# A change to a kernel

A Trainium2 kernel in raw Bass. Each change is traced through the code before it is run; then its result is given, and at the end why.

## The inputs

From the reference program:

~~~python
D_MODEL = 2048
BATCH = 1
SEQ = 256
DEPTH = 2
N_MIXERS = 2
N_HEADS = 8
HEAD_DIM = 128
V_DIM = 2 * HEAD_DIM
ATTN_WIDTH = N_HEADS * V_DIM
DIFF_QKV_COLS = 2 * N_HEADS * HEAD_DIM * 2 + N_HEADS * V_DIM
SW_GROUPS = ((128, 1), (512, 4), (2048, 16))
N_SW_GROUPS = len(SW_GROUPS)
SW_STEPS = 128
SW_GROUP_COLS = 2 * N_HEADS * HEAD_DIM + N_HEADS * V_DIM
BLOCK = 128
NUM_BUCKETS = 32
MAX_DISTANCE = 2048
D_FF = 5632
CONV_WIDTH = 3
EPS = 1e-6
NEG = -1e30
N_DIFF_LAYERS = (DEPTH + 1) // 2
N_DIL_LAYERS = DEPTH // 2
kernel_name = "hybrid_diffattn_dilated_convffn"
_drawn_inputs = setup_inputs
def setup_inputs(seed: int = 0) -> dict:
    key = jax.random.key(seed)
    ks = jax.random.split(key, 20)
    f32 = jnp.float32
    nrm = lambda k, shape, s: jax.random.normal(k, shape, f32) * s
    gain = lambda k, shape: 1.0 + 0.02 * jax.random.normal(k, shape, f32)
    return {
        "x": jax.random.normal(ks[0], (BATCH, SEQ, D_MODEL), f32),
        "rel_bias": nrm(ks[1], (NUM_BUCKETS, N_HEADS), 0.2),
        "ln_mix": gain(ks[2], (DEPTH, D_MODEL)),
        "ln_ffn": gain(ks[3], (DEPTH, D_MODEL)),
        "a_w_qkv": nrm(ks[4], (N_DIFF_LAYERS, D_MODEL, DIFF_QKV_COLS), D_MODEL ** -0.5),
        "a_q_norm": gain(ks[5], (N_DIFF_LAYERS, HEAD_DIM)),
        "a_k_norm": gain(ks[6], (N_DIFF_LAYERS, HEAD_DIM)),
        "a_lambda": nrm(ks[7], (N_DIFF_LAYERS, 4, HEAD_DIM), 0.1),
        "a_subln": gain(ks[8], (N_DIFF_LAYERS, V_DIM)),
        "a_w_o": nrm(ks[9], (N_DIFF_LAYERS, ATTN_WIDTH, D_MODEL), ATTN_WIDTH ** -0.5),
        "b_w_qkv": nrm(ks[10], (N_DIL_LAYERS, D_MODEL, N_SW_GROUPS * SW_GROUP_COLS), D_MODEL ** -0.5),
        "b_q_norm": gain(ks[11], (N_DIL_LAYERS, N_SW_GROUPS, HEAD_DIM)),
        "b_k_norm": gain(ks[12], (N_DIL_LAYERS, N_SW_GROUPS, HEAD_DIM)),
        "b_w_o": nrm(ks[13], (N_DIL_LAYERS, ATTN_WIDTH, D_MODEL), ATTN_WIDTH ** -0.5),
        "f_w_up": nrm(ks[14], (DEPTH, D_MODEL, 2 * D_FF), D_MODEL ** -0.5),
        "f_conv_w": nrm(ks[15], (DEPTH, CONV_WIDTH, 2 * D_FF), CONV_WIDTH ** -0.5),
        "f_conv_b": nrm(ks[16], (DEPTH, 2 * D_FF), 0.02),
        "f_w_down": nrm(ks[17], (DEPTH, D_FF, D_MODEL), D_FF ** -0.5),
    }
def setup_inputs(seed=0):
    import zlib
    import numpy as np
    out = dict(_drawn_inputs(seed))
    spreads = {}
    factors = {'ln_ffn': 3.289,
     'a_q_norm': 3.63,
     'a_k_norm': 4.001,
     'a_subln': 3.91,
     'b_q_norm': 23.109,
     'b_k_norm': 25.391,
     'f_conv_b': 3.319}
    for name, (base, spread) in spreads.items():
        noise = np.random.default_rng([zlib.crc32(name.encode()), seed]).standard_normal(out[name].shape)
        drawn = base * np.exp(spread * noise) if base else spread * noise
        out[name] = jnp.asarray(drawn.astype(out[name].dtype))
    for name, factor in factors.items():
        out[name] = (out[name] * factor).astype(out[name].dtype)
    return out
~~~

## The kernel

This version passes the check below. Parts that the changes do not touch are left out, as marked.

~~~python
import math
from contextlib import ExitStack, contextmanager
import numpy as np
import concourse.bass as bass
from concourse import mybir
F32 = mybir.dt.float32
F32R = mybir.dt.float32r
I32 = mybir.dt.int32
ALU = mybir.AluOpType
ACT = mybir.ActivationFunctionType
AX = mybir.AxisListType
P = 128
SEQ, D = 256, 2048
M = SEQ // P
KB = D // P
H, HD, VD = 8, 128, 256
F = 5632
FB = F // P
# ... lines 19 to 22 left out
G = len(GROUPS)
MASKED = -1e30
LAM_INIT = 0.8 - 0.6 * math.exp(-0.3 * 0)
W = 2048
SLOTS = 4
LEAD = 2
A_HEAD, B_HEAD, OUT, UP_PAIR, UP_PAIRS, DOWN = 8, 12, 16, 8, FB // 4, FB
A0 = 0
AO0 = A0 + H * A_HEAD
UP0 = (AO0 + OUT, 0)
DN0 = (UP0[0] + UP_PAIR * UP_PAIRS, 0)
B0 = DN0[0] + DOWN
BO0 = B0 + H * B_HEAD
UP0 = (UP0[0], BO0 + OUT)
DN0 = (DN0[0], UP0[1] + UP_PAIR * UP_PAIRS)
END = DN0[1] + DOWN
assert all(x % SLOTS == 0 for x in (AO0, *UP0, *DN0, B0, BO0, A_HEAD, B_HEAD, OUT, UP_PAIR, DOWN))
def loads_of(c):
    if A0 <= c < AO0:
# ... lines 42 to 51 stand in the diff
KINDS = 1 + G
# ... lines 53 to 75 left out
class Chain:
    def __init__(self, engine, sem):
        self.engine, self.sem, self.n, self.offset = engine, sem, 0, 0
    def step(self, instruction):
        instruction.then_inc(self.sem, 1)
        self.n += 1
    def settle(self):
        self.engine.wait_ge(self.sem, self.n + self.offset)
    @contextmanager
    def loop(self, turn, turns, steps):
        start, self.offset = self.n, turn * steps
        yield
        assert self.n - start == steps, (self.n - start, steps)
        self.n, self.offset = start + steps * turns, 0
def trunk(nc, x, rel_bias, ln_mix, ln_ffn, a_w_qkv, a_q_norm, a_k_norm, a_lambda, a_subln, a_w_o,
# ... lines 91 to 94 left out
    with ExitStack() as ctx:
        def sb(name, shape, dt=F32):
            return ctx.enter_context(nc.sbuf_tensor(name, shape, dt))
        def sem(name):
            return ctx.enter_context(nc.semaphore(name))
        w_raw = sb("w_raw", [P, SLOTS, W])
        w_hi = sb("w_hi", [P, SLOTS, W], F32R)
        w_lo = sb("w_lo", [P, SLOTS, W], F32R)
        xT = sb("xT", [P, KB, 2, SEQ], F32R)
        resid = sb("resid", [P, M, D])
        ident = sb("ident", [P, P])
        gains = sb("gains", [P, GAINS])
        conv = sb("conv", [P, 2, 4, 2 * FB])
# ... lines 108 to 114 stand in the diff
            n = int(np.prod(dims))
            assert at + n <= 14848
            v = phase[:, at:at + n]
            if len(dims) == 2:
                v = v.rearrange("p (a b) -> p a b", b=dims[1])
            if len(dims) == 3:
                v = v.rearrange("p (a b c) -> p a b c", b=dims[1], c=dims[2])
            return v
# ... lines 123 to 135 left out
        b_qT = part(3072, G, SEQ)
        b_kT = part(3840, G, SEQ)
        b_v = part(4608, G * M, VD)
        b_lg = part(6144, 1152)
        b_pT = part(7296, 9, P)
        b_sq = part(7296, G * M, 256)
        b_bias = part(8960, G, SEQ)
        b_mask = part(9728, G, SEQ)
# ... lines 144 to 152 stand in the diff
        t_rel = part(6656, H)
        t_lam = part(11776, 4, HD)
        t_gain = part(12288, P)
# ... lines 156 to 158 left out
        r_ss, r_r, r_t = small[:, 8:10], small[:, 10:12], small[:, 12:14]
# ... lines 160 to 164 left out
        x_in = [sem(f"x_in{q}") for q in range(4)]
        (
            ident_in, onehot_in, mask_in, rel_in, lam_in, gain_in, small_gain_in, conv_in
        ) = (sem(n) for n in (
# ... lines 169 to 173 left out
        ) = (sem(n) for n in (
            "pe_setup", "bias_rows_made", "bias_rows_out", "bias_wide_out", "a_row_in", "a_bias_ready",
            "b_mask_in", "gains_ready", "lam_prod", "lam_exp", "lam_ready", "consts_ready"))
# ... lines 177 to 184 stand in the diff
         a_lg_ready, a_nmx, a_probs, a_diff, a_ta, a_aT_ready, a_pv, a_rstd, a_on, a_to, a_oT_act,
         a_oT_dve) = (sem(n) for n in (
# ... lines 187 to 189 left out
        (b_raw_act, b_raw_dve, b_sq_ready, b_qkn, b_vheld, b_tqk, b_qT_ready, b_kT_ready, b_scores, b_row_in, b_bias_ready,
         b_lg_ready, b_nmx, b_exp, b_rden, b_probs, b_tp, b_pT_act, b_pT_dve, b_pv, b_oT_act,
         b_oT_dve) = (sem(n) for n in (
# ... lines 193 to 204 stand in the diff
        def at_least(engine, s, value):
# ... lines 206 to 216 stand in the diff
        def _(sp):
            def load_x(q):
                cols = slice(512 * q, 512 * (q + 1))
                src = x[0].rearrange("(m p) d -> p m d", p=P)[:, :, cols]
                sp.dma_start(resid[:, :, cols], src).then_inc(x_in[q], 16)
            def free_slot(c, more=0):
                at_least(sp, lo_ready, c - SLOTS + 1 + more)
            def load_a_head(c, h, more=0):
                for j in range(A_HEAD):
# ... lines 226 to 230 left out
                    if j < 4:
                        tile = w_raw[:, slot, :].rearrange("p (k c) -> p k c", k=4)
                        for s in range(2):
                            src = rows[:, 2048 * s:2048 * (s + 1)].rearrange("(k p) c -> p k c", p=P)
                            sp.dma_start(tile[:, :, 256 * s:256 * (s + 1)],
                                         src[:, :, bass.ts(h, 256)]).then_inc(w_in[slot], 16)
                    else:
                        src = rows[:, 4096:6144].rearrange("(k p) c -> p k c", p=P)[:, :, bass.ts(h, 256)]
                        dst = w_raw[:, slot, 0:1024].rearrange("p (k c) -> p k c", k=4)
                        sp.dma_start(dst, src).then_inc(w_in[slot], 16)
            def load_b_head(c, h, more=0):
                for j in range(B_HEAD):
# ... lines 243 to 246 left out
                    for at, n, first in ((0, HD, 0), (HD, HD, 1024), (256, VD, 2048)):
                        src = rows[:, first:first + H * n].rearrange("(k p) c -> p k c", p=P)[:, :, bass.ts(h, n)]
                        sp.dma_start(dst[:, :, at:at + n], src).then_inc(w_in[slot], 16)
            def load_out(c, w):
                for j in range(OUT):
                    slot = (c + j) % SLOTS
                    free_slot(c + j)
                    src = w[0, 256 * (j % 8):256 * (j % 8 + 1), 1024 * (j // 8):1024 * (j // 8 + 1)].rearrange(
                        "(k p) c -> p k c", p=P)
                    dst = w_raw[:, slot, :].rearrange("p (k c) -> p k c", k=2)
                    sp.dma_start(dst, src).then_inc(w_in[slot], 16)
            def load_ffn(layer):
                c = UP0[layer]
                with sp.Fori(0, UP_PAIRS) as t:
# ... lines 261 to 271 stand in the diff
                    for j in range(4):
                        slot = (c + j) % SLOTS
                        free_slot(c + j, t * 4)
                        src = rows[:, bass.ts(t, 1), j, :].rearrange("p t c -> p (t c)")
                        sp.dma_start(w_raw[:, slot, :], src).then_inc(w_in[slot], 16)
# ... lines 277 to 285 left out
            for q in range(4):
                sp.wait_ge(r_add, 12 + q + 1)
                sp.dma_start(out[0].rearrange("(m p) d -> p m d", p=P)[:, :, 512 * q:512 * (q + 1)],
                             resid[:, :, 512 * q:512 * (q + 1)]).then_inc(out_done, 16)
            sp.wait_ge(out_done, 64)
# ... lines 291 to 336 left out
        def _(act):
            def split(c, more=0, width=W, rate=RATE):
                if c >= END:
                    return
                slot = c % SLOTS
                act.wait_ge(w_in[slot], landed(c) + more * rate)
                at_least(act, used, c - SLOTS + 1 + more)
                nc.scalar.activation(w_hi[:, slot, 0:width], w_raw[:, slot, 0:width], ACT.Copy).then_inc(hi_ready, 1)
# ... lines 345 to 455 left out
            def split_o(oT, oT_act, oT_dve, hd):
                act.wait_ge(oT_act, hd + 1)
                act.wait_ge(oT_dve, hd + 1)
                nc.scalar.activation(xT[:, 2 * hd:2 * hd + 2, 0, :], oT[:, 2 * hd:2 * hd + 2, :],
                                     ACT.Copy).then_inc(xs_hi, 1)
            def out_proj(c, n, gain, oT, oT_act, oT_dve, attend, steps):
                chunk_used(act, c - 1)
                for j in range(OUT):
# ... lines 464 to 471 left out
                    if j == 7:
                        for q in range(2):
                            act.wait_ge(r_add, 4 * (n - 1) + q + 1)
                            squares(n, q)
# ... lines 476 to 516 stand in the diff
                    for j in range(8):
                        split(c + 4 + j + LEAD, t * 8)
# ... lines 519 to 529 left out
                if layer == 0:
                    take_xT(n, G_MIX + KB, 0)
# ... lines 532 to 541 stand in the diff
                at_least(act, b_tqk, h)
                at_least(act, b_vheld, h)
                if is_turn(h, 0) and g == 0:
                    act.wait_ge(r_rstd, 3)
                nc.scalar.activation(b_raw[:, 2 * g, :], psum[:, b_bank(g, odd), :], ACT.Copy,
                                     scale=r_r[:, 0:1]).then_inc(b_raw_act, 1)
# ... lines 548 to 551 left out
            def b_attend(j, h, steps):
                if j == 0:
                    b_squares(h)
                if j == steps[0]:
                    act.wait_ge(b_tqk, h + 1)
# ... lines 557 to 563 stand in the diff
                    act.wait_ge(b_nmx, h + 1)
                    nc.scalar.activation(b_lg[:, 0:768], b_lg[:, 0:768], ACT.Exp, bias=nmx[:, 1:2],
# ... lines 566 to 570 left out
                    nc.scalar.activation(b_lg[:, 768:1152], b_lg[:, 768:1152], ACT.Copy,
                                         scale=rden[:, 0:1]).then_inc(b_probs, 1)
# ... lines 573 to 584 stand in the diff
                    split(c + j + LEAD, more, W, B_RATE)
                    if is_turn(h, 0):
# ... lines 587 to 595 left out
            act.dma_start(ident[:, :], identity).then_inc(ident_in, 16)
# ... lines 597 to 618 left out
        def _(dve):
            chain = Chain(dve, dve_chain)
            def split(c, more=0, width=W):
                if c >= END:
                    return
                slot = c % SLOTS
                dve.wait_ge(hi_ready, c + 1 + more)
                nc.vector.tensor_tensor(w_lo[:, slot, 0:width], w_raw[:, slot, 0:width], w_hi[:, slot, 0:width],
                                        ALU.subtract).then_inc(lo_ready, 1)
# ... lines 628 to 671 left out
            def add_quarter(q, banks):
                for m in range(M):
                    r = resid[:, m, 512 * q:512 * (q + 1)]
                    ins = nc.vector.tensor_tensor(r, psum[:, banks[m], :], r, ALU.add)
                ins.then_inc(r_add, 1)
# ... lines 677 to 774 left out
            def split_o(oT, hd):
# ... lines 776 to 778 left out
                nc.vector.tensor_tensor(xT[:, k, 1, :], oT[:, k, :], xT[:, k, 0, :], ALU.subtract).then_inc(xs_lo, 1)
            def out_proj(c, n, gain, oT, attend, steps):
                for j in range(OUT):
# ... lines 782 to 789 left out
                    if j in (7, 15):
# ... lines 791 to 852 stand in the diff
                        split(c + 4 + j + LEAD, t * 8)
# ... lines 854 to 862 left out
                for q in range(4):
                    if q < 3:
# ... lines 865 to 883 stand in the diff
                at_least(dve, b_tqk, h)
                at_least(dve, b_vheld, h)
                nc.vector.tensor_scalar(b_raw[:, 2 * g + 1, :], psum[:, b_bank(g, odd) + 1, :], r_r[:, 1:2], None,
                                        ALU.mult).then_inc(b_raw_dve, 1)
            def b_norm(h):
# ... lines 889 to 894 left out
                nc.vector.tensor_tensor(v, v, r, ALU.mult).then_inc(b_qkn, 1)
            def b_attend(j, h, steps):
                if j == 0:
                    b_norm(h)
                if j == steps[0]:
                    dve.wait_ge(b_tqk, h + 1)
# ... lines 901 to 907 stand in the diff
                    dve.wait_ge(b_scores, h + 1)
                    dve.wait_ge(b_bias_ready, h + 1)
# ... lines 910 to 918 stand in the diff
                    dve.wait_ge(b_lg_ready, h + 1)
# ... lines 920 to 922 left out
                    nc.vector.tensor_scalar(nmx[:, 0:2], mx[:, 0:2], -1.0, None, ALU.mult).then_inc(b_nmx, 1)
                    dve.wait_ge(b_exp, h + 1)
                    nc.vector.reciprocal(rden[:, 0:2], den[:, 0:2]).then_inc(b_rden, 1)
# ... lines 926 to 938 stand in the diff
                    if is_turn(h, 0):
                        begin(2, G_MIX + KB, j)
# ... lines 941 to 991 left out
        def _(pe):
            def part_of(ring, slot, at, n):
                return ring[:, slot, at:at + n]
# ... lines 995 to 1070 left out
            def a_head(c, h, more=0):
                for j in range(A_HEAD):
# ... lines 1073 to 1081 left out
                    if is_turn(h, 0) and j < 4:
                        pe.wait_ge(xT_lo, 4 * j + 4)
# ... lines 1084 to 1096 left out
            def out_proj(c, n, first_read, second_read, attend, steps):
                def read(semaphores, count):
                    for semaphore in semaphores:
                        pe.wait_ge(semaphore, count)
                read(*first_read)
                for j in range(OUT):
# ... lines 1103 to 1109 stand in the diff
                    if j in (8, 9):
                        transpose_resid(n, j - 8)
# ... lines 1112 to 1180 stand in the diff
                            block_ready(1 + j // 4, t)
                        down_chunk(layer, c + 4 + j, t * 8, 4 + j)
                for j in range(8):
                    if j % 4 == 0:
                        block_ready(9 + j // 4)
                    down_chunk(layer, c + 36 + j, 0, 4 + j, last=(j == 7))
# ... lines 1187 to 1196 stand in the diff
                    pe.wait_ge(b_qkn, h + 1)
                    at_least(pe, b_oT_act, h)
                    at_least(pe, b_oT_dve, h)
                    for g in range(G):
# ... lines 1201 to 1207 stand in the diff
                    pe.wait_ge(b_qT_ready, h + 1)
# ... lines 1209 to 1217 stand in the diff
                    pe.wait_ge(b_probs, h + 1)
# ... lines 1219 to 1232 stand in the diff
                            both = b_pT[:, 3 * g:3 * g + 2, :].rearrange("p a b -> p (a b)")
# ... lines 1234 to 1239 left out
            def b_head(c, h, odd, more=0):
                for j in range(B_HEAD):
# ... lines 1242 to 1245 left out
                    if is_turn(h, 0) and j < 4:
                        pe.wait_ge(xT_lo, KB * 2 + 4 * j + 4)
# ... lines 1248 to 1303 left out
~~~

## The check

Each version is built for the chip and then run in the instruction-level simulator with its race detector on. The run must end, and the outputs must be finite and agree with the reference within bounds. A version can fail by a data race, a semaphore race, a deadlock, NaN or inf, wrong values, a read of memory that it has not written, or a refusal by the build. The simulator fills memory that was never written with NaN and refuses most reads of bytes that still belong to an earlier tile.

## Change 1, to the kernel above

~~~diff
--- before.py
+++ after.py
@@ -42,10 +42,12 @@
         return 2 if (c - A0) % A_HEAD < 4 else 1
     if B0 <= c < BO0:
         return 3
+    if UP0[0] <= c < DN0[0] or UP0[1] <= c < DN0[1]:
+        return 2
     return 1
 def landed(c):
     return 16 * sum(loads_of(i) for i in range(c % SLOTS, c + 1, SLOTS))
-A_RATE, B_RATE, RATE = 16 * 3 // A_HEAD, 16 * 9 // B_HEAD, 16 // SLOTS
+A_RATE, B_RATE, UP_RATE, RATE = 16 * 3 // A_HEAD, 16 * 9 // B_HEAD, 16 * 2 // SLOTS, 16 // SLOTS
 G_MIX, G_FFN, G_AQ, G_AK, G_BQ, G_BK, G_SUB = 0, 32, 64, 65, 66, 69, 72
 GAINS = 74
 ROW = 384
@@ -108,7 +110,6 @@
         sub_g = sb("sub_g", [P, 2])
         nlam = sb("nlam", [P, 1])
         small = sb("small", [P, 96])
-        rstd_row = sb("rstd_row", [P, SEQ])
         psum = ctx.enter_context(nc.psum_tensor("psum", [P, 8, 512], F32))
         phase = sb("phase", [P, 14848])
         def part(at, *dims):
@@ -144,9 +145,8 @@
         b_row = part(10496, SEQ)
         b_oT = part(10752, KB, SEQ)
         hT = part(0, FB, SEQ)
-        u = part(11264, 4, SEQ + 2)
-        c_gate = part(12296, 4, SEQ)
-        c_val = part(13320, 4, SEQ)
+        u = part(11264, 2 * M, 512)
+        c_gate = part(13312, 4, SEQ)
         t_onehot = part(5632, ROW)
         t_mask = part(6016, 1, SEQ)
         t_rows = part(6272, ROW)
@@ -177,8 +177,7 @@
         w_in = [sem(f"w_in{s}") for s in range(SLOTS)]
         hi_ready, lo_ready, used = sem("w_hi_ready"), sem("w_lo_ready"), sem("w_used")
         dve_chain = sem("dve_chain")
-        r_add, r_sq, r_rstd, rstd_ps, rstd_row_ready = (sem(n) for n in (
-            "r_add", "r_sq", "r_rstd", "rstd_ps", "rstd_row_ready"))
+        r_add, r_sq, r_rstd = (sem(n) for n in ("r_add", "r_sq", "r_rstd"))
         xT_ps, xT_hi, xT_lo = sem("xT_ps"), sem("xT_hi"), sem("xT_lo")
         xs_hi, xs_lo = sem("xs_hi"), sem("xs_lo")
         (a_qk_act, a_qk_dve, a_sq_ready, a_qkn, a_tqk, a_qT_ready, a_kT_ready, a_v_act, a_v_dve, a_scores,
@@ -193,12 +192,9 @@
              "b_raw_act", "b_raw_dve", "b_sq_ready", "b_qkn", "b_vheld", "b_tqk", "b_qT_ready", "b_kT_ready",
              "b_scores", "b_row_in", "b_bias_ready", "b_lg_ready", "b_nmx", "b_exp", "b_rden", "b_probs", "b_tp",
              "b_pT_act", "b_pT_dve", "b_pv", "b_oT_act", "b_oT_dve"))
-        (
-            gate_low, val_low, gate_read, val_read, gate_scaled, val_scaled, gate_init, val_init,
-            gate_taps, silu_ready, h_ready
-        ) = (sem(n) for n in (
-            "gate_low", "val_low", "gate_read", "val_read", "gate_scaled", "val_scaled", "gate_init",
-            "val_init", "gate_taps", "silu_ready", "h_ready"))
+        (gate_u, val_u, gate_t, val_t, gate_init, val_init, gate_taps, val_taps, silu_ready, h_ready) = (
+            sem(n) for n in ("gate_u", "val_u", "gate_t", "val_t", "gate_init", "val_init", "gate_taps", "val_taps",
+                             "silu_ready", "h_ready"))
         down_quarter = sem("down_quarter")
         out_done = sem("out_done")
         block = ctx.enter_context(nc.Block())
@@ -206,11 +202,21 @@
             if not (isinstance(value, int) and value <= 0):
                 engine.wait_ge(s, value)
         def xT_bank(n, k):
-            return 4 + k // 2 % 4 if n == 0 else k // 2
+            if n == 0:
+                return 4 + k // 2 % 4
+            return k // 2 if n == 1 else k // 2 ^ 4
         def is_turn(turn, n):
             return isinstance(turn, int) and turn == n
         def b_bank(g, odd):
-            return 2 * ((g + odd) % 2)
+            return 4 + 2 * ((g + odd) % 2)
+        def up_bank(layer, odd, tile=0):
+            return 4 * ((odd + layer) % 2) + 2 * tile
+        def down_bank(layer, q):
+            return (2 * q + 4 * (1 - layer)) % 8
+        def out_bank(n, half):
+            return 4 * half if n == 1 else 4 - 4 * half
+        def block_of(prev, b):
+            return bass.ds(prev * 4 + b, 1)
         def chunk_used(engine, c, more=0):
             engine.wait_ge(used, c + 1 + more)
         @block.sync
@@ -261,11 +267,10 @@
                     for j in range(UP_PAIR):
                         slot = (c + j) % SLOTS
                         free_slot(c + j, t * UP_PAIR)
-                        half = F * (j // 4)
-                        src = f_w_up[layer, 512 * (j % 4):512 * (j % 4 + 1), half:half + F].rearrange(
-                            "(k p) c -> p k c", p=P)[:, :, bass.ts(t, 512)]
-                        dst = w_raw[:, slot, :].rearrange("p (k c) -> p k c", k=4)
-                        sp.dma_start(dst, src).then_inc(w_in[slot], 16)
+                        rows = f_w_up[layer, 256 * j:256 * (j + 1), :].rearrange("(k p) c -> p k c", p=P)
+                        dst = w_raw[:, slot, :].rearrange("p (i c) -> p i c", i=4)
+                        sp.dma_start(dst[:, 1:3, :], rows[:, :, 0:F][:, :, bass.ts(t, 512)]).then_inc(w_in[slot], 16)
+                        sp.dma_start(dst[:, 0::3, :], rows[:, :, F:2 * F][:, :, bass.ts(t, 512)]).then_inc(w_in[slot], 16)
                 c = DN0[layer]
                 rows = f_w_down[layer].rearrange("(t j p) c -> p t j c", p=P, j=4)
                 with sp.Fori(0, DOWN // 4) as t:
@@ -476,41 +481,58 @@
                     if j in (9, 11):
                         chunk_used(act, c + j)
                         take_xT(n, gain, (j - 9) // 2)
-            def conv_init(c, more, layer, tile, low, ready, init, dst, t, tg):
+            def up_take(c, more, layer, odd, tg):
                 chunk_used(act, c, more)
-                at_least(act, h_ready, tg)
-                nc.scalar.activation(dst, psum[:, 4 * tile:4 * tile + 4, SEQ:2 * SEQ], ACT.Copy).then_inc(low, 1)
-                split(c + LEAD + 1, more)
-                act.wait_ge(ready, tg + 1)
+                if is_turn(tg, UP_PAIRS * layer):
+                    act.wait_ge(r_rstd, 2 * layer + 2)
+                at_least(act, val_t, tg)
+                for i in range(2 * M):
+                    ready = (gate_u, val_u)[i // M]
+                    ins = nc.scalar.activation(u[:, i, :], psum[:, up_bank(layer, odd) + i, :], ACT.Copy,
+                                               scale=r_r[:, i % M:i % M + 1])
+                    if i % M == M - 1:
+                        ins.then_inc(ready, 1)
+            def conv_init(layer, odd, tile, t, tg):
+                act.wait_ge((gate_t, val_t)[tile], tg + 1)
                 for b in range(4):
                     ch = bass.ds(t * 4 + (FB * tile + b), 1)
-                    nc.scalar.activation(dst[:, b, :], u[:, b, 2:SEQ + 2], ACT.Identity,
-                                         scale=conv[:, layer, 2, ch], bias=conv[:, layer, 3, ch]).then_inc(init, 1)
-            def up_pair(layer, n, c, t, tg, more=0):
+                    src = psum[:, up_bank(layer, odd, tile) + b // 2, SEQ * (b % 2):SEQ * (b % 2 + 1)]
+                    dst = hT[:, block_of(t, b), :] if tile else c_gate[:, b:b + 1, :]
+                    nc.scalar.activation(dst, src.rearrange("p (a b) -> p a b", a=1), ACT.Identity,
+                                         scale=conv[:, layer, 2, ch],
+                                         bias=conv[:, layer, 3, ch]).then_inc((gate_init, val_init)[tile], 1)
+            def silu(tg):
+                act.wait_ge(gate_taps, tg + 1)
+                nc.scalar.activation(c_gate, c_gate, ACT.Silu).then_inc(silu_ready, 1)
+            def up_block(layer, n, c, odd, t, tg, more=0):
+                first, last = is_turn(t, 0), is_turn(t, UP_PAIRS - 1)
                 for j in range(UP_PAIR):
-                    if j % 4 or (j == 0 and is_turn(t, 0)):
-                        split(c + j + LEAD, more)
-                    if is_turn(t, 0):
+                    if first or j > 0:
+                        split(c + j + LEAD, more, W, RATE if last else UP_RATE)
+                    if j == 1 and not first:
+                        conv_init(layer, 1 - odd, 0, t - 1, tg - 1)
+                        conv_init(layer, 1 - odd, 1, t - 1, tg - 1)
+                    if j == 2 and not first:
+                        silu(tg - 1)
+                    if first:
                         begin(n, G_FFN + KB * layer, j, 2)
-                        if j == 2:
-                            act.wait_ge(rstd_ps, layer + 1)
-                            nc.scalar.activation(rstd_row[:, :], psum[:, 4, 0:SEQ], ACT.Copy).then_inc(rstd_row_ready, 1)
-                    if is_turn(t, UP_PAIRS - 1) and j in (5, 6):
-                        chunk_used(act, c + j - 1)
-                        split_h(layer, j - 5)
-                    if j == 3:
-                        conv_init(c + j, more, layer, 0, gate_low, gate_scaled, gate_init, c_gate, t, tg)
-                    if j == 4:
-                        act.wait_ge(gate_taps, tg + 1)
-                        nc.scalar.activation(c_gate, c_gate, ACT.Silu).then_inc(silu_ready, 1)
-                    if j == 7:
-                        conv_init(c + j, more, layer, 1, val_low, val_scaled, val_init, c_val, t, tg)
+                    if last and j in (3, 5):
+                        chunk_used(act, c + j - 2)
+                        split_h(layer, (j - 3) // 2)
+                split(c + UP_PAIR + LEAD, more, W, RATE if last else UP_RATE)
+                if not first:
+                    act.wait_ge(h_ready, tg)
+                up_take(c + UP_PAIR - 1, more, layer, odd, tg)
             def split_h(layer, b, t=0):
                 slot = 4 * b if b == 0 else 4 + 4 * ((b - 1) % 2)
                 nc.scalar.activation(xT[:, slot:slot + 4, 0, :], hT[:, bass.ds(4 * b + 8 * t, 4), :],
                                      ACT.Copy).then_inc(xs_hi, 1)
             def down(layer, c, n):
-                for j in range(1, 4):
+                split(c + 1 + LEAD)
+                conv_init(layer, 0, 0, UP_PAIRS - 1, UP_PAIRS * (layer + 1) - 1)
+                conv_init(layer, 0, 1, UP_PAIRS - 1, UP_PAIRS * (layer + 1) - 1)
+                silu(UP_PAIRS * (layer + 1) - 1)
+                for j in range(2, 4):
                     split(c + j + LEAD)
                 act.wait_ge(h_ready, UP_PAIRS * (layer + 1))
                 with act.Fori(0, 4) as t:
@@ -532,10 +554,13 @@
                     take_xT(n, G_MIX + KB, 1)
             def ffn(layer, n):
                 c = UP0[layer]
-                up_pair(layer, n, c, 0, UP_PAIRS * layer)
-                with act.Fori(1, UP_PAIRS - 1) as t:
-                    up_pair(layer, n, c + UP_PAIR, t, t + UP_PAIRS * layer, (t - 1) * UP_PAIR)
-                up_pair(layer, n, c + UP_PAIR * (UP_PAIRS - 1), UP_PAIRS - 1, UP_PAIRS * (layer + 1) - 1)
+                g = UP_PAIRS * layer
+                up_block(layer, n, c, 0, 0, g)
+                with act.Fori(0, UP_PAIRS // 2 - 1) as t:
+                    for i in (1, 2):
+                        up_block(layer, n, c + i * UP_PAIR, i % 2, t * 2 + i, t * 2 + (g + i), t * (2 * UP_PAIR))
+                for i in (UP_PAIRS - 2, UP_PAIRS - 1):
+                    up_block(layer, n, c + i * UP_PAIR, i % 2, i, g + i)
                 down(layer, DN0[layer], n + 1)
             def b_take(c, g, h, odd, more):
                 chunk_used(act, c, more)
@@ -557,7 +582,7 @@
                     at_least(act, b_scores, h)
                     for g in range(G):
                         at = SEQ * (g % 2)
-                        ins = nc.scalar.activation(b_qT[:, g, :], psum[:, 4 + g // 2, at:at + SEQ], ACT.Copy,
+                        ins = nc.scalar.activation(b_qT[:, g, :], psum[:, g // 2, at:at + SEQ], ACT.Copy,
                                                    scale=gains[:, G_BQ + g:G_BQ + g + 1])
                     ins.then_inc(b_qT_ready, 1)
                 if j == steps[1]:
@@ -573,12 +598,12 @@
                 if j == steps[2]:
                     act.wait_ge(b_tp, h + 1)
                     at_least(act, b_pv, h)
-                    nc.scalar.activation(b_pT[:, 0:4, :], psum[:, 4, :].rearrange("p (a b) -> p a b", a=4),
+                    nc.scalar.activation(b_pT[:, 0:4, :], psum[:, 0, :].rearrange("p (a b) -> p a b", a=4),
                                          ACT.Copy).then_inc(b_pT_act, 1)
                 if j == steps[3]:
                     act.wait_ge(b_pv, h + 1)
                     nc.scalar.activation(b_oT[:, bass.ds(2 * h, 1), :],
-                                         psum[:, 7, 0:SEQ].rearrange("p (a b) -> p a b", a=1),
+                                         psum[:, 3, 0:SEQ].rearrange("p (a b) -> p a b", a=1),
                                          ACT.Copy).then_inc(b_oT_act, 1)
             def b_head(c, h, odd, more=0):
                 for j in range(B_HEAD):
@@ -791,62 +816,59 @@
                         half = j // 8
                         chunk_used(dve, c + j)
                         for q in range(2):
-                            add_quarter(2 * half + q, (4 * half + 2 * q, 4 * half + 2 * q + 1))
+                            add_quarter(2 * half + q, (out_bank(n, half) + 2 * q, out_bank(n, half) + 2 * q + 1))
                     if j in (9, 11):
                         take_xT(n, gain, (j - 9) // 2)
-            def taps(layer, tile, dst, init, t, tg, last):
+            def taps(layer, odd, tile, t, tg):
+                def row(b, first):
+                    return hT[:, block_of(t, b), first:SEQ] if tile else c_gate[:, b:b + 1, first:SEQ]
+                def moved(b, by):
+                    at = SEQ * (b % 2)
+                    return psum[:, up_bank(layer, odd, tile) + b // 2, at:at + SEQ - by].rearrange("p (a b) -> p a b", a=1)
                 for b in range(4):
                     ch = bass.ds(t * 4 + (FB * tile + b), 1)
-                    dve.wait_ge(init, 4 * tg + b + 1)
+                    dve.wait_ge((gate_init, val_init)[tile], 4 * tg + 2 * (b // 2) + 2)
                     chain.step(nc.vector.scalar_tensor_tensor(
-                        out=dst[:, b, :], in0=u[:, b, 1:SEQ + 1], scalar=conv[:, layer, 1, ch], in1=dst[:, b, :],
+                        out=row(b, 1), in0=moved(b, 1), scalar=conv[:, layer, 1, ch], in1=row(b, 1),
                         op0=ALU.mult, op1=ALU.add))
                 chain.settle()
                 for b in range(4):
                     ch = bass.ds(t * 4 + (FB * tile + b), 1)
                     ins = nc.vector.scalar_tensor_tensor(
-                        out=dst[:, b, :], in0=u[:, b, 0:SEQ], scalar=conv[:, layer, 0, ch], in1=dst[:, b, :],
+                        out=row(b, 2), in0=moved(b, 2), scalar=conv[:, layer, 0, ch], in1=row(b, 2),
                         op0=ALU.mult, op1=ALU.add)
-                last(ins)
-            def up_pair(layer, n, c, t, tg, more=0):
+                ins.then_inc((gate_taps, val_taps)[tile], 1)
+            def gated(t, tg):
+                dve.wait_ge(val_taps, tg + 1)
+                dve.wait_ge(silu_ready, tg + 1)
+                h = hT[:, bass.ds(t * 4, 4), :]
+                nc.vector.tensor_tensor(h, c_gate, h, ALU.mult).then_inc(h_ready, 1)
+            def up_block(layer, n, c, odd, t, tg, more=0):
+                first, last = is_turn(t, 0), is_turn(t, UP_PAIRS - 1)
                 for j in range(UP_PAIR):
-                    if j % 4 or (j == 0 and is_turn(t, 0)):
+                    if first or j > 0:
                         split(c + j + LEAD, more)
-                    if is_turn(t, 0):
+                    if j == 1 and not first:
+                        taps(layer, 1 - odd, 0, t - 1, tg - 1)
+                        taps(layer, 1 - odd, 1, t - 1, tg - 1)
+                    if first:
                         begin(n, G_FFN + KB * layer, j)
-                    if is_turn(t, UP_PAIRS - 1) and j in (5, 6):
-                        split_h(layer, j - 5)
-                    if j == 3 or j == 7:
-                        tile = j // 4
-                        chunk_used(dve, c + j, more)
-                        acc = psum[:, 4 * tile:4 * tile + 4, :]
-                        dve.wait_ge(val_low if tile else gate_low, tg + 1)
-                        read, scaled = (val_read, val_scaled) if tile else (gate_read, gate_scaled)
-                        inner = u[:, :, 2:SEQ + 2]
-                        nc.vector.tensor_tensor(inner, acc[:, :, 0:SEQ], c_val if tile else c_gate,
-                                                ALU.add).then_inc(read, 1)
-                        dve.wait_ge(read, tg + 1)
-                        if is_turn(t, 0) and tile == 0:
-                            dve.wait_ge(rstd_row_ready, layer + 1)
-                        nc.vector.tensor_tensor(inner, inner, rstd_row[:, :].unsqueeze(1).to_broadcast([P, 4, SEQ]),
-                                                ALU.mult).then_inc(scaled, 1)
-                        split(c + j + LEAD + 1, more)
-                        dve.wait_ge(scaled, tg + 1)
-                    if j == 3:
-                        taps(layer, 0, c_gate, gate_init, t, tg, lambda ins: ins.then_inc(gate_taps, 1))
-                    if j == 7:
-                        taps(layer, 1, c_val, val_init, t, tg, chain.step)
-                        chain.settle()
-                        dve.wait_ge(silu_ready, tg + 1)
-                        nc.vector.tensor_tensor(hT[:, bass.ds(t * 4, 4), :], c_gate, c_val,
-                                                ALU.mult).then_inc(h_ready, 1)
+                    if j == 2 and not first:
+                        gated(t - 1, tg - 1)
+                    if last and j in (3, 5):
+                        split_h(layer, (j - 3) // 2)
+                split(c + UP_PAIR + LEAD, more)
             def split_h(layer, b, t=0):
                 slot = 4 * b if b == 0 else 4 + 4 * ((b - 1) % 2)
                 dve.wait_ge(xs_hi, splits[0] + b + 1 + 2 * t)
                 nc.vector.tensor_tensor(xT[:, slot:slot + 4, 1, :], hT[:, bass.ds(4 * b + 8 * t, 4), :],
                                         xT[:, slot:slot + 4, 0, :], ALU.subtract).then_inc(xs_lo, 1)
             def down(layer, c):
-                for j in range(1, 4):
+                split(c + 1 + LEAD)
+                taps(layer, 0, 0, UP_PAIRS - 1, UP_PAIRS * (layer + 1) - 1)
+                taps(layer, 0, 1, UP_PAIRS - 1, UP_PAIRS * (layer + 1) - 1)
+                gated(UP_PAIRS - 1, UP_PAIRS * (layer + 1) - 1)
+                for j in range(2, 4):
                     split(c + j + LEAD)
                 with dve.Fori(0, 4) as t:
                     for j in range(8):
@@ -865,19 +887,20 @@
                         dve.wait_ge(down_quarter, 3 * layer + q + 1)
                     else:
                         chunk_used(dve, c + DOWN - 1)
-                    add_quarter(q, (2 * q, 2 * q + 1))
+                    add_quarter(q, (down_bank(layer, q), down_bank(layer, q) + 1))
                     if q == 2 and layer == 0:
                         take_xT(2, G_MIX + KB, 0)
                 if layer == 0:
                     take_xT(2, G_MIX + KB, 1)
             def ffn(layer, n):
-                chain.step(nc.vector.memset(u[:, :, 0:2], 0.0))
-                chain.settle()
                 c = UP0[layer]
-                up_pair(layer, n, c, 0, UP_PAIRS * layer)
-                with dve.Fori(1, UP_PAIRS - 1) as t, chain.loop(t - 1, UP_PAIRS - 2, 9):
-                    up_pair(layer, n, c + UP_PAIR, t, t + UP_PAIRS * layer, (t - 1) * UP_PAIR)
-                up_pair(layer, n, c + UP_PAIR * (UP_PAIRS - 1), UP_PAIRS - 1, UP_PAIRS * (layer + 1) - 1)
+                g = UP_PAIRS * layer
+                up_block(layer, n, c, 0, 0, g)
+                with dve.Fori(0, UP_PAIRS // 2 - 1) as t, chain.loop(t, UP_PAIRS // 2 - 1, 16):
+                    for i in (1, 2):
+                        up_block(layer, n, c + i * UP_PAIR, i % 2, t * 2 + i, t * 2 + (g + i), t * (2 * UP_PAIR))
+                for i in (UP_PAIRS - 2, UP_PAIRS - 1):
+                    up_block(layer, n, c + i * UP_PAIR, i % 2, i, g + i)
                 down(layer, DN0[layer])
             def b_take(c, g, h, odd, more):
                 chunk_used(dve, c, more)
@@ -901,7 +924,7 @@
                     at_least(dve, b_scores, h)
                     for g in range(G):
                         at = SEQ * (g % 2)
-                        ins = nc.vector.tensor_scalar(b_kT[:, g, :], psum[:, 6 + g // 2, at:at + SEQ],
+                        ins = nc.vector.tensor_scalar(b_kT[:, g, :], psum[:, 2 + g // 2, at:at + SEQ],
                                                       gains[:, G_BK + g:G_BK + g + 1], None, ALU.mult)
                     ins.then_inc(b_kT_ready, 1)
                 if j == steps[1]:
@@ -910,9 +933,9 @@
                     lg1 = b_lg[:, 0:768].rearrange("p (a b) -> p a b", a=3)
                     lg0 = b_lg[:, 768:1152].rearrange("p (a b) -> p a b", a=3)
                     for dst, src, bias in (
-                            (lg1[:, 0:2, :], psum[:, 4, :].rearrange("p (a b) -> p a b", a=2), b_bias[:, 0:2, :]),
-                            (lg1[:, 2:3, :], psum[:, 5, 0:256].rearrange("p (a b) -> p a b", a=1), b_bias[:, 2:3, :]),
-                            (lg0, psum[:, 7, 0:384].rearrange("p (a b) -> p a b", a=3), b_bias[:, :, P:SEQ])):
+                            (lg1[:, 0:2, :], psum[:, 0, :].rearrange("p (a b) -> p a b", a=2), b_bias[:, 0:2, :]),
+                            (lg1[:, 2:3, :], psum[:, 1, 0:256].rearrange("p (a b) -> p a b", a=1), b_bias[:, 2:3, :]),
+                            (lg0, psum[:, 3, 0:384].rearrange("p (a b) -> p a b", a=3), b_bias[:, :, P:SEQ])):
                         ins = nc.vector.scalar_tensor_tensor(out=dst, in0=src, scalar=SCALE, in1=bias, op0=ALU.mult,
                                                              op1=ALU.add)
                     ins.then_inc(b_lg_ready, 1)
@@ -926,13 +949,13 @@
                 if j == steps[2]:
                     dve.wait_ge(b_tp, h + 1)
                     at_least(dve, b_pv, h)
-                    nc.vector.tensor_copy(b_pT[:, 4:6, :], psum[:, 5, 0:256].rearrange("p (a b) -> p a b", a=2))
+                    nc.vector.tensor_copy(b_pT[:, 4:6, :], psum[:, 1, 0:256].rearrange("p (a b) -> p a b", a=2))
                     nc.vector.tensor_copy(b_pT[:, 6:9, :],
-                                          psum[:, 6, 0:384].rearrange("p (a b) -> p a b", a=3)).then_inc(b_pT_dve, 1)
+                                          psum[:, 2, 0:384].rearrange("p (a b) -> p a b", a=3)).then_inc(b_pT_dve, 1)
                 if j == steps[3]:
                     dve.wait_ge(b_pv, h + 1)
                     nc.vector.tensor_copy(b_oT[:, bass.ds(2 * h + 1, 1), :],
-                                          psum[:, 5, 0:SEQ].rearrange("p (a b) -> p a b", a=1)).then_inc(b_oT_dve, 1)
+                                          psum[:, 1, 0:SEQ].rearrange("p (a b) -> p a b", a=1)).then_inc(b_oT_dve, 1)
             def b_head(c, h, odd, more=0):
                 for j in range(B_HEAD):
                     split(c + j + LEAD, more)
@@ -1103,7 +1126,7 @@
                     if j < 8:
                         splits[0] += 1
                         pe.wait_ge(xs_lo, splits[0])
-                    b = 4 * (j // 8)
+                    b = out_bank(n, j // 8)
                     moving(c + j, 0, (2 * (j % 8), 2 * (j % 8) + 1), 512, [(b, b + 1), (b + 2, b + 3)],
                            j % 8 == 0, j % 8 == 7, (lambda: read(*second_read)) if j == 0 else None)
                     attend(j, H - 1, steps)
@@ -1112,69 +1135,68 @@
             def up_chunk(c, more, j, bank):
                 slot = c % SLOTS
                 pe.wait_ge(lo_ready, c + 1 + more)
-                for i in range(4):
-                    k = 4 * j + i
+                for i, tiles in enumerate(((1, 0), (2, 3))):
+                    k = 2 * j + i
+                    for half, tile in enumerate(tiles):
+                        hi, lo = part_of(w_hi, slot, 512 * tile, 512), part_of(w_lo, slot, 512 * tile, 512)
+                        for m in range(M):
+                            xh, xl = xT[:, k, 0, P * m:P * (m + 1)], xT[:, k, 1, P * m:P * (m + 1)]
+                            o = psum[:, bank + 2 * half + m, :]
+                            pe.matmul(o, xh, hi, start=(k == 0), stop=False)
+                            pe.matmul(o, xh, lo, start=False, stop=False)
+                            ins = pe.matmul(o, xl, hi, start=False, stop=(k == KB - 1))
+                ins.then_inc(used, 1)
+            def turn_u(layer, odd, tg):
+                for tile in range(2):
+                    pe.wait_ge((gate_u, val_u)[tile], tg + 1)
                     for b in range(4):
-                        at = 512 * i + P * b
-                        both = psum[:, bank + b, :].rearrange("p (a b) -> p a b", a=2)
-                        def high():
-                            return pe.matmul(both, w_hi[:, slot, at:at + P], xT[:, k, :, :], start=(k == 0),
-                                             stop=(k == KB - 1))
-                        def low():
-                            return pe.matmul(psum[:, bank + b, 0:SEQ], w_lo[:, slot, at:at + P], xT[:, k, 0, :],
-                                             start=False, stop=False)
-                        if k == 0:
-                            high()
-                            ins = low()
-                        else:
-                            low()
-                            ins = high()
-                ins.then_inc(used, 1)
-            def up_pair(layer, n, c, tg, more=0):
-                first = isinstance(tg, int) and tg % UP_PAIRS == 0
+                        for m in range(M):
+                            at = SEQ * (b % 2) + P * m
+                            ins = pe.transpose(psum[:, up_bank(layer, odd, tile) + b // 2, at:at + P],
+                                               u[:, 2 * tile + m, P * b:P * (b + 1)], ident[:, :])
+                    ins.then_inc((gate_t, val_t)[tile], 1)
+            def up_block(layer, n, c, odd, t, tg, more=0):
+                first = is_turn(t, 0)
                 for j in range(UP_PAIR):
-                    if j == 0:
-                        at_least(pe, gate_read, tg)
-                    if j == 4:
-                        at_least(pe, val_read, tg)
-                        if first:
-                            pe.wait_ge(rstd_row_ready, n // 2 + 1)
-                    if first and j < 4:
-                        pe.wait_ge(xT_lo, KB * n + 4 * j + 4)
-                    up_chunk(c + j, more, j % 4, 4 * (j // 4))
+                    if first:
+                        pe.wait_ge(xT_lo, KB * n + 2 * j + 2)
+                    up_chunk(c + j, more, j, up_bank(layer, odd))
                     if first:
                         begin(n, j)
-                    if first and j == 2:
-                        pe.wait_ge(r_rstd, n + 1)
-                        pe.wait_ge(xT_lo, KB * (n + 1))
-                        for m in range(M):
-                            ins = pe.matmul(psum[:, 4, P * m:P * (m + 1)], r_r[:, m:m + 1].to_broadcast([P, P]),
-                                            ident[:, :], start=True, stop=True)
-                        ins.then_inc(rstd_ps, 1)
-            def down_chunk(layer, c, more, slot_k, first=False, last=False):
+                    elif j == 0:
+                        turn_u(layer, 1 - odd, tg - 1)
+                if not first:
+                    pe.wait_ge(val_taps, tg)
+            def down_part(layer, c, more, slot_k, quarters, first=False, last=False):
                 slot = c % SLOTS
                 pe.wait_ge(lo_ready, c + 1 + more)
-                for q in range(4):
-                    if first and q == 0:
-                        pe.wait_ge(gate_read, UP_PAIRS * (layer + 1))
-                    if first and q == 2:
-                        pe.wait_ge(val_read, UP_PAIRS * (layer + 1))
+                for q in quarters:
                     hi, lo = part_of(w_hi, slot, 512 * q, 512), part_of(w_lo, slot, 512 * q, 512)
                     for m in range(M):
                         xh, xl = xT[:, slot_k, 0, P * m:P * (m + 1)], xT[:, slot_k, 1, P * m:P * (m + 1)]
-                        o = psum[:, 2 * q + m, :]
+                        o = psum[:, down_bank(layer, q) + m, :]
                         pe.matmul(o, xh, hi, start=first, stop=False)
                         pe.matmul(o, xh, lo, start=False, stop=False)
                         ins = pe.matmul(o, xl, hi, start=False, stop=last)
                     if last and q < 3:
                         ins.then_inc(down_quarter, 1)
-                ins.then_inc(used, 1)
+                return ins
+            def down_chunk(layer, c, more, slot_k, last=False):
+                down_part(layer, c, more, slot_k, range(4), last=last).then_inc(used, 1)
             def down(layer, c):
                 def block_ready(b, t=0):
                     pe.wait_ge(xs_lo, splits[0] + b + 1 + 2 * t)
                 block_ready(0)
                 for j in range(4):
-                    down_chunk(layer, c + j, 0, j, first=(j == 0))
+                    down_part(layer, c + j, 0, j, (0, 1), first=(j == 0))
+                    if j == 0:
+                        turn_u(layer, 0, UP_PAIRS * (layer + 1) - 1)
+                for j in range(4):
+                    if j == 0:
+                        pe.wait_ge(gate_taps, UP_PAIRS * (layer + 1))
+                        down_part(layer, c + j, 0, j, (2,), first=True)
+                        pe.wait_ge(val_taps, UP_PAIRS * (layer + 1))
+                    down_part(layer, c + j, 0, j, (3,) if j == 0 else (2, 3), first=(j == 0)).then_inc(used, 1)
                 with pe.Fori(0, 4) as t:
                     for j in range(8):
                         if j % 4 == 0:
@@ -1187,10 +1209,13 @@
                 splits[0] += DOWN // 4
             def ffn(layer, n):
                 c = UP0[layer]
-                up_pair(layer, n, c, UP_PAIRS * layer)
-                with pe.Fori(1, UP_PAIRS - 1) as t:
-                    up_pair(layer, n, c + UP_PAIR, t + UP_PAIRS * layer, (t - 1) * UP_PAIR)
-                up_pair(layer, n, c + UP_PAIR * (UP_PAIRS - 1), UP_PAIRS * (layer + 1) - 1)
+                g = UP_PAIRS * layer
+                up_block(layer, n, c, 0, 0, g)
+                with pe.Fori(0, UP_PAIRS // 2 - 1) as t:
+                    for i in (1, 2):
+                        up_block(layer, n, c + i * UP_PAIR, i % 2, t * 2 + i, t * 2 + (g + i), t * (2 * UP_PAIR))
+                for i in (UP_PAIRS - 2, UP_PAIRS - 1):
+                    up_block(layer, n, c + i * UP_PAIR, i % 2, i, g + i)
                 down(layer, DN0[layer])
             def b_attend(j, h, steps):
                 if j == steps[0]:
@@ -1201,7 +1226,7 @@
                         for s in range(2):
                             for m in range(M):
                                 at = SEQ * (g % 2) + P * m
-                                ins = pe.transpose(psum[:, 4 + 2 * s + g // 2, at:at + P],
+                                ins = pe.transpose(psum[:, 2 * s + g // 2, at:at + P],
                                                    b_raw[:, 2 * g + m, HD * s:HD * (s + 1)], ident[:, :])
                     ins.then_inc(b_tqk, 1)
                 if j == steps[1]:
@@ -1209,9 +1234,9 @@
                     pe.wait_ge(b_kT_ready, h + 1)
                     for g in range(G):
                         at = SEQ * (g % 2)
-                        pe.matmul(psum[:, 4 + g // 2, at:at + SEQ], b_qT[:, g, P:SEQ], b_kT[:, g, :], start=True, stop=True)
+                        pe.matmul(psum[:, g // 2, at:at + SEQ], b_qT[:, g, P:SEQ], b_kT[:, g, :], start=True, stop=True)
                     for g in range(G):
-                        ins = pe.matmul(psum[:, 7, P * g:P * (g + 1)], b_qT[:, g, 0:P], b_kT[:, g, 0:P],
+                        ins = pe.matmul(psum[:, 3, P * g:P * (g + 1)], b_qT[:, g, 0:P], b_kT[:, g, 0:P],
                                         start=True, stop=True)
                     ins.then_inc(b_scores, 1)
                 if j == steps[2]:
@@ -1219,14 +1244,14 @@
                     for i in range(9):
                         g = i // 3
                         src = P * (2 * G + g, 2 * g, 2 * g + 1)[i % 3]
-                        bank, at = (4, P * i) if i < 4 else (5, P * (i - 4)) if i < 6 else (6, P * (i - 6))
+                        bank, at = (0, P * i) if i < 4 else (1, P * (i - 4)) if i < 6 else (2, P * (i - 6))
                         ins = pe.transpose(psum[:, bank, at:at + P], b_lg[:, src:src + P], ident[:, :])
                     ins.then_inc(b_tp, 1)
                 if j == steps[3]:
                     pe.wait_ge(b_pT_act, h + 1)
                     pe.wait_ge(b_pT_dve, h + 1)
                     pe.wait_ge(b_vheld, h + 1)
-                    for e, bank in enumerate((7, 5)):
+                    for e, bank in enumerate((3, 1)):
                         def keys(g, b):
                             return b_v[:, 2 * g + b, P * e:P * (e + 1)]
                         for g in range(G):
~~~

### Trace

1. Hunks in order.
- `loads_of` returns 2 for up chunks; `UP_RATE` is added.
- `rstd_row`, `rstd_ps` and `rstd_row_ready` go.
- `u` becomes `[2*M, 512]` at 11264, `c_gate` moves to 13312, `c_val` goes.
- The conv semaphores are replaced.
- Bank helpers are added; `xT_bank` and `b_bank` change.
- SP loads each up chunk with two DMAs.
- ACT gains `up_take`, `conv_init`, `silu`, `up_block`, and a new start of `down`.
- B attention moves to banks 0-3.
- DVE gets new `taps`, `gated`, `down`, `add_quarter` banks, and a 16-step chain loop.
- PE gets a new `up_chunk`, `turn_u`, a two-pass start of `down`, and `out_bank`.

2. Space. `hT` takes 44*256 = 11264 words. `u` ends at 11264+2048 = 13312 and `c_gate` at 14336, below 14848. The removed `rstd_row` frees SBUF. `u` and `c_gate` overlap `b_oT` (10752..14848). The first `u` write follows `chunk_used` of up chunk 7, which PE reaches only after reading the split output of `b_oT` through `xs_lo`. That alias closes.

3. Load layout. `dst[:, 1:3, :]` holds gate rows k=0,1; `dst[:, 0::3, :]` holds value k=0 in tile 0 and k=1 in tile 3. `enumerate(((1, 0), (2, 3)))` takes gate from 1 then 2 and value from 0 then 3. These match, and `k = 2 * j + i` matches rows `256 * j`.

4. Load counts. A slot gets one chunk in four, each worth 32, so the rate is 8 per chunk = `UP_RATE`. In the loop `more = 16t` and static chunks reach c+26, all up chunks. At t=3, block 8 splits up to c+74 of 88. Blocks 9 and 10 have `more=0`, so the `RATE` choice has no effect. Is a chunk split twice or skipped? Block 0 splits c+2..c+9, then c+10. Block 1 starts at c+11 and ends at c+18. Block 10 ends at DN0+2; `down` does DN0+3, then 4 and 5, then the loop from 6. None is missed.

5. Block counts. `UP_PAIRS = 11`; `Fori(0, 4)` covers blocks 1..8, then 9 and 10. On DVE each block steps the chain 4+4 times, so 16 per trip; after four trips n = start+64. The assertion holds, and the removed memset took its own step and settle with it.

6. Banks at the layer start. Layer 0: `up_bank(0,0)` = 0..3, while n=1 transposes of k 8..15 use 4..7. Layer 1: up uses 4..7, and `k // 2 ^ 4` puts k 8..15 in 0..3. At j=0 PE waits only for k 0,1, yet writes four banks that held k 0..7. Are k 2..7 still unread? PE also waits `lo_ready` for c+1. That split comes at DVE's j=14 of `out_proj`, after its `take_xT` calls at 9 and 11, so all four banks are consumed. Block 1's banks are free after the j=7 wait, `KB * n + 16`, which covers k 15.

7. Removed PE wait on `r_rstd`. The scale now enters through `up_take`, which waits `2 * layer + 2`: 2 and 4, equal to the old `n + 1` for n=1,3. The output has tokens on partitions, in bank `2 * half + m`, and `scale=r_r[:, i % M:...]` picks the same m. The bodies of `begin` are left out. The old PE required every `xT_lo` at j=2; the new one needs k 8,9 only at j=4, a weaker demand.

8. `u`, middle block tg. ACT waits `used` through its eighth chunk and `val_t` >= tg, so the prior transposes have read `u`. After `gate_u`, PE overwrites the first two banks with transposes while ACT may still copy the last two; these are different banks. PE touches the last two after `val_u`. Each transpose lands at `SEQ * (b % 2) + P * m`, filling both token halves of each channel block.

9. ACT and DVE on transposed banks. ACT reads bank b//2 for b=0,1, then b=2,3. DVE waits `4 * tg + 2 * (b // 2) + 2`, so it enters a bank only after both of ACT's reads there. Is the count right at tg=0? Values 2,2,4,4 against one increment per b: yes. The second tap pass follows `chain.settle()`, covering same-engine read after write. One PSUM input per instruction is legal, and no GpSimd is involved.

10. Conv values. `moved(b, 1)` reads tokens 0..254 into `row(b, 1)`, tokens 1..255; by=2 likewise. Token 0 gets only the third tap and bias, which equals zero padding. The old memset of `u` is not needed.

11. `c_gate` and `hT`. ACT's `silu` waits `gate_taps`. `gated` waits `val_taps` and `silu_ready`. The next gate `conv_init` writes `c_gate` in the following block, after `act.wait_ge(h_ready, tg)` at the end of this one. Value rows go to their own block of `hT`, which only DVE's taps and `gated` read before `h_ready`.

12. Bank reuse. At the end of block tg PE waits `val_taps` >= tg, so block tg-1 is fully tapped before block tg+1 writes its banks. DVE takes gate taps before value taps, and each follows ACT's reads. Block 1 waits for g+1 before block 2 returns to the first four banks.

13. Is there a cycle? Block t on ACT: split rel 3 needs only the previous block used; `conv_init` needs `turn_u`, which PE issues after chunk 0, whose weights were split earlier. `silu` needs DVE taps, which need `conv_init`. DVE's split rel 3 precedes taps and split rel 4 precedes `gated`; ACT's hi for rel 4 precedes `silu`. PE's closing `val_taps` wait needs none of its later work. No cycle appears.

14. `down`. Block 10 has odd=0: banks 0..3 in layer 0, 4..7 in layer 1. `down_bank` gives quarters 0,1 the other four. Pass one reads all four slots before any `used`; DN chunk 3 is split before `conv_init` and taps, so `lo_ready` reaches c+4. DN chunk 4 needs `used` c+1 from pass two, which waits for taps already ahead of that split on DVE. Quarter 2 starts after `gate_taps`, quarter 3 after `val_taps`. Each bank gets `start` once, at j=0; `used` rises once per chunk. `add_quarter` uses the same `down_bank`.

15. `split_h` moves to j=3 and 5. Chunks 0,1 cover k 0..3 and chunks 0..3 cover k 0..7, exactly the `xT` slots overwritten. The waits are `chunk_used(c+1)` and `(c+3)`. These close.

16. B phase. Projections move to 4..7 and attention to 0..3. n=2 transposes use 4..7 for k 0..7 and 0..3 for the rest; layer 0 quarters 0,1 sit in 4..7 too. `out_bank(3, 0)` = 4 and then 0, with `xT_bank(3, k<8)` = 4..7. It is a consistent exchange by four. The printed B psum reads and writes agree (4 to 0, 5 to 1, 6 to 2, 7 to 3). Left-out B lines cannot be checked.

17. Forecast. No fault was found. The riskiest new access is DVE's tap read of PSUM banks beside ACT and PE; `4 * tg + 2 * (b // 2) + 2` and `pe.wait_ge(val_taps, tg)` close it. The residue of doubt lies in left-out lines and in how the builder takes the dynamic access patterns. A pass is expected.

Verdict before the run: it passes the check (chance of passing: 84 in 100).

### Result

The version passed the check. It also gave the right result on a Trainium2 chip.

## Why change 1 passed

A near version failed with a data race:

~~~text
PsumBankConflict: PSUM bank conflict (core 0): DVE READ(psum) and the earlier Activation READ(psum) both use PSUM bank 0, partitions 0-31, and nothing orders them: the earlier instruction is Activation instruction #326 and engine DVE is only synchronized with Activation instructions through #325.
Prior Instruction I-1448 : ACT Activation out=[dt.float32@phase_set+13568:[[14848, 128], [1, 256]]] in=[dt.float32@psum_set+256:[[4096, 128], [1, 256]], dt.float32@conv_set:R[Activation_tmp_1440][[704, 128], [1, 1]], dt.float32@conv_set:R[Activation_tmp_1446][[704, 128], [1, 1]], 0] func=ActivationFunctionType.Identity  update:S[gate_init]++1
[cut]
~~~

From that version to this one:

~~~diff
--- before.py
+++ after.py
@@ -828,5 +828,5 @@
                 for b in range(4):
                     ch = bass.ds(t * 4 + (FB * tile + b), 1)
-                    dve.wait_ge((gate_init, val_init)[tile], 4 * tg + b + 1)
+                    dve.wait_ge((gate_init, val_init)[tile], 4 * tg + 2 * (b // 2) + 2)
                     chain.step(nc.vector.scalar_tensor_tensor(
                         out=row(b, 1), in0=moved(b, 1), scalar=conv[:, layer, 1, ch], in1=row(b, 1),
~~~

The tightest place is the convolution. ACT's `conv_init` and DVE's `taps` now both read transposed values from PSUM, and each bank holds two channel blocks (`b // 2` picks the bank, `SEQ * (b % 2)` the half). The PSUM skill page decides the case: two engines must not access one bank and quadrant together, even when both only read disjoint columns.

ACT increments `gate_init` or `val_init` once per b. The wait `4 * tg + 2 * (b // 2) + 2` asks for 2, 2, 4, 4 at `tg` = 0, so DVE enters a bank only after both ACT reads of it.

The near version waits for `4 * tg + b + 1`: 1, 2, 3, 4. Its b=0 wait orders the data in row 0, but not ACT's b=1 read. The message shows this. ACT #326 reads at `psum_set+256`, the second half of bank 0, and writes `phase_set+13568`, which is 13312 + 256, row 1 of `c_gate`. DVE is synchronized only through #325, likely the b=0 read. The b=2 wait would leave bank 1 open in the same way, against ACT's b=3 read (not run alone).

Bank reuse by PE is held off by `pe.wait_ge(val_taps, tg)`.

The trace in hindsight. The forecast was right. Step 9 decided it: "it enters a bank only after both of ACT's reads there", with waits 2,2,4,4. That is the line whose older form raced in the near version. Step 12 rightly closes the reuse of banks by PE. 

Step 6 puts the split at `j=14` and the `xT` reads before it; that split line and the body of `take_xT` are left out. Steps 7 and 16 also rest partly on unprinted lines (`begin`, parts of B attention). The pass in the simulator and the right result on the chip settle the doubt about dynamic access patterns; for the left-out lines they show no fault in these runs, but prove no order by themselves.

To carry over. When a change makes ScalarE and VectorE read packed blocks from one PSUM bank, check that the wait covers the other engine's last access to that bank and quadrant, not just the block whose data is needed.
